# A change to a kernel

A Trainium2 kernel in Tile. Each change is traced through the code before it is run; then its result is given, and at the end why.

## The inputs

From the reference program:

~~~python
D_MODEL = 1024
BATCH = 1
SEQ = 1024
DEPTH = 2
DEC_BATCH = 8
DEC_SEQ = 1
PAST_LEN = 4096
PAGE_SIZE = 128
N_MIXERS = 2
N_META = 16
GLA_HEADS = 4
GLA_DK = D_MODEL // 2 // GLA_HEADS
GLA_DV = D_MODEL // GLA_HEADS
GLA_RANK = 16
GLA_TAU = 16.0
GLA_CHUNK = 64
GLA_IN = 2 * GLA_HEADS * GLA_DK + 2 * GLA_HEADS * GLA_DV + GLA_RANK
DIFF_HEADS = 8
DIFF_DH = D_MODEL // (2 * DIFF_HEADS)
DIFF_DV = 2 * DIFF_DH
DIFF_IN = 2 * (DIFF_HEADS * 2 * DIFF_DH) + DIFF_HEADS * DIFF_DV
ROT_DIM = DIFF_DH // 4
ROPE_THETA = 500000.0
Q_BLOCK = 128
D_FF = 4 * D_MODEL
LN_EPS = 1e-5
DEEPNORM_ALPHA = (2 * DEPTH) ** 0.25
DEEPNORM_BETA = (8 * DEPTH) ** -0.25
N_GLA_LAYERS = (DEPTH + 1) // 2
N_DIFF_LAYERS = DEPTH // 2
kernel_name = "gla_diffattn_hybrid_step"
F32 = jnp.float32
~~~

The reference program's inputs, by name, type and shape:

~~~text
x_prompt: float32 [1, 1024, 1024]
x_sample: float32 [8, 1, 1024]
state_gla: float32 [1, 8, 4, 128, 256]
cache_k: float32 [1, 320, 128, 8, 128]
cache_v: float32 [1, 320, 128, 8, 128]
page_table: int32 [8, 32]
meta_tokens: float32 [16, 1024]
gla_w_in: float32 [1, 1024, 3088]
gla_w_gate: float32 [1, 16, 512]
gla_b_gate: float32 [1, 512]
gla_norm: float32 [1, 256]
gla_w_out: float32 [1, 1024, 1024]
diff_w_in: float32 [1, 1024, 3072]
diff_lambda: float32 [1, 4, 64]
diff_norm: float32 [1, 128]
diff_w_out: float32 [1, 1024, 1024]
mlp_w1: float32 [2, 1024, 4096]
mlp_w2: float32 [2, 4096, 1024]
ln_mix_g: float32 [2, 1024]
ln_mix_b: float32 [2, 1024]
ln_mlp_g: float32 [2, 1024]
ln_mlp_b: float32 [2, 1024]
~~~

## The kernel

This version passes the check below. Parts that the changes do not touch are left out, as marked.

~~~python
import math
from contextlib import ExitStack, contextmanager, nullcontext
import numpy as np
import concourse.bass as bass
import concourse.tile as tile
from concourse import mybir
from concourse.bass import ds
from concourse._compat import with_exitstack
F32 = mybir.dt.float32
F32R = mybir.dt.float32r
U8 = mybir.dt.uint8
I32 = mybir.dt.int32
AF = mybir.ActivationFunctionType
ALU = mybir.AluOpType
AX = mybir.AxisListType
PSUM = bass.MemoryType.PSUM
DRAM = bass.MemoryType.DRAM
P = 128
D = 1024
T = 1024
NB = 8
NM = 16
NS = 8
TS = 32
GH = 4
FF = 4096
NPG = 32
ALPHA = 4.0 ** 0.25
EPS = 1e-5
NEG = -1e30
LAM_INIT = 0.8 - 0.6 * math.exp(-0.3)
PGB = 10
RUN = 4
HOLD = range(212, 228)
HTB = 1
LEVELS = (64, 32, 16, 8, 4, 2, 1)
ROPE_INV = 500000.0 ** (-np.arange(0, 16, 2, dtype=np.float64) / 16)
def _rope(pos):
    ang = pos.astype(np.float32)[:, None] * ROPE_INV.astype(np.float32)[None, :]
    c, s = np.cos(ang), np.sin(ang)
    return np.concatenate([c, c, -s, s], axis=1).astype(np.float32)
# ... lines 42 to 44 left out
    def put(name, a):
        a = np.asarray(a, np.float32).reshape(P, -1)
        at = sum(b.shape[1] for b in out)
        cols[name] = (at, at + a.shape[1])
        out.append(a)
# ... lines 50 to 63 left out
CF, CCOL, CM = _consts()
class Quad:
    def __init__(self, t):
        self.t = t
    def __getitem__(self, at):
        return self.t[2 * at[1] + at[2].start // 512]
class Halves:
    def __init__(self, t):
        self.t = t
    def __getitem__(self, at):
        p, k, s = at
        c = s.start // 512
        t = self.t[c]
        if isinstance(t, list):
            t, k = t[k // 4], k % 4
        return t[p, k, s.start - 512 * c : s.stop - 512 * c]
UP_W = {1: [(0, 0)], 2: [(0, 1)], 5: [(1, 0), (1, 1)], 6: ["run", (0, 0)], 4: [(1, 1)], 3: ["run", (0, 1)], 7: [(0, 0), (1, 0), "new"]}
UP_X = {1: [(0, 0)], 2: [(1, 0)], 5: [(0, 1), (0, 0)], 6: [(1, 1), "run"], 4: [(1, 0), "run"], 3: [(1, 1)], 7: [(0, 1), (1, 1)]}
DOWN_H = {1: [(0, 0)], 2: [(0, 1)], 5: [(1, 0), (1, 1)], 6: [(0, 0), "run"], 3: [(0, 1), "run"], 4: [(1, 1)], 7: [(1, 0), (0, 0)]}
DOWN_W = {1: [(0, 0)], 2: [(1, 0)], 5: [(0, 0), (0, 1)], 6: ["run", (1, 1)], 4: ["run", (1, 0)], 3: [(1, 1)], 7: [(1, 1), (0, 1), "new"]}
@with_exitstack
def hybrid_step(ctx, tc, A, dbg=None, upto=9):
    nc = tc.nc
    V, S, G, TE = nc.vector, nc.scalar, nc.gpsimd, nc.tensor
    dma = nc.sync.dma_start
    def bc(ap, shape, axis):
        return ap.unsqueeze(axis).broadcast_to(shape)
    cp = ctx.enter_context(tc.tile_pool(name="cp", bufs=1))
    wsp = ctx.enter_context(tc.tile_pool(name="wsp", bufs=2))
    wrp = ctx.enter_context(tc.tile_pool(name="wrp", bufs=2))
    banks = {}
    def open_banks(**counts):
        if banks:
            banks["stack"].close()
            banks.clear()
        banks["stack"] = ctx.enter_context(ExitStack())
        for name, n in counts.items():
            banks[name] = banks["stack"].enter_context(tc.tile_pool(name=name, bufs=n, space=PSUM, reuse_waits="tile"))
    open_banks(mm=3, ax=3, sm=2)
    def pairt():
        return banks["pr"].tile([P, 2, 512], F32, name="prt")
    def mmt():
        return banks["mm"].tile([P, 512], F32, name="mmt") if "mm" in banks else pairt()[:, 0]
    def axt():
        return banks["ax"].tile([P, 512], F32, name="axt")
    def smt():
        return banks["sm"].tile([P, 512], F32, name="smt")
    def cload(name, pool=cp):
        a, b = CCOL[name]
        t = pool.tile([P, b - a], F32, name="c_" + name)
        dma(t, A["cf"][:, a:b])
        return t
    dr = ctx.enter_context(tc.tile_pool(name="dr", bufs=1, space=DRAM))
    A["qs"] = dr.tile([NS, D], F32, name="qs")
    A["vs"] = dr.tile([NS, D], F32, name="vs")
    A["xres"] = dr.tile([T, D], F32, name="xres")
    A["sxd"] = dr.tile([P, NB, TS], F32, name="sxd")
    A["qd"] = dr.tile([T, D], F32, name="qd")
    A["srow"] = dr.tile([P, 512], F32, name="srow")
    ident = cload("ident")
    S.preload_act_table_set("natural_log_exp_and_others")
    TH = 512 + NS // 2
    def xh_part(c, i):
        return cp.tile([P, 4, TH], F32R, name="XH%d%d" % (c, i), tag="XH%d%d" % (c, i))
    XH = Halves([[xh_part(c, i) for i in range(2)] for c in range(2)])
    XL = Halves([cp.tile([P, NB, TH], F32R, name="XL%d" % c, tag="XL%d" % c) for c in range(2)])
    Y = cp.tile([P, 8192], F32, name="Y")
    Yt = Y.rearrange("p (t n) -> p t n", n=D)
    Yh = Y.rearrange("p (h t e) -> p h t e", h=GH, e=256)
    mhalf = cp.tile([P, 8], F32, name="mhalf")
    V.memset(mhalf, -0.5)
    lnp = cp.tile([P, 4, 2, NB], F32, name="lnp")
    def unit(n, *srcs):
        hi = wsp.tile([P, 2048], F32R, name="whi")
        lo = wsp.tile([P, 2048], F32R, name="wlo")
        at = 0
        for src in srcs:
            step = 512 // n
            for x in range(0, src.shape[1], step):
                raw = wrp.tile([P, 512], F32, name="raw")
# ... lines 144 to 149 left out
    def kunit(w, c0):
        return unit(256, w.rearrange("(k p) n -> p k n", p=P)[:, :, c0 : c0 + 256])
    def split(hi, lo, src, eng=V):
        S.copy(hi, src)
        return eng.tensor_tensor(lo, src, hi.bitcast(F32), op=ALU.subtract)
    def mm3(ps, ah, al, bh, bl, first, last):
        TE.matmul(ps, ah, bh, start=first, stop=False)
        TE.matmul(ps, ah, bl, start=False, stop=False)
        return TE.matmul(ps, al, bh, start=False, stop=last)
    p1 = ExitStack()
    gp = p1.enter_context(tc.tile_pool(name="gp", bufs=1))
    g2 = p1.enter_context(tc.tile_pool(name="g2", bufs=2))
    g8 = p1.enter_context(tc.tile_pool(name="g8", bufs=5))
    swp = p1.enter_context(tc.tile_pool(name="swp", bufs=2))
    spool = p1.enter_context(tc.tile_pool(name="spool", bufs=1))
    s2p = p1.enter_context(tc.tile_pool(name="s2p", bufs=2))
    def t2():
        return g8.tile([P, 512], F32, name="t2")
    def s4():
        return spool.tile([P, 1024], F32, name="s4")
    def s2():
        return s2p.tile([P, 512], F32, name="s2")
    def swt():
        return swp.tile([P, 2, D], F32, name="swt")
    def sload(src):
        t = swt()
        dma(t.rearrange("p k n -> p (k n)"), src)
        return t.rearrange("p k n -> p (k n)")
    def sload2(w, k, eng=None):
        t = swt()
        swl.append(dma(t, w[k * P : (k + 2) * P, :].rearrange("(k p) n -> p k n", p=P)).ins)
        return t
    swl = []
    sx = gp.tile([P, NB, TS], F32, name="sx")
    masks = gp.tile([P, 5, TS], U8, name="masks")
    Ats = [gp.tile([P, 4, P], F32, name="At%d" % i) for i in range(2)]
    for t in Ats:
        V.memset(t, 0.0)
    ones = gp.tile([P, P], F32, name="ones")
    V.memset(ones, 1.0)
    def x_in(c, j):
        cs = slice(256 * j, 256 * j + 256)
        dma(Yt[:, 4 * c : 4 * c + 4, cs], A["x_prompt"][0, 512 * c : 512 * c + 512, cs].rearrange("(t p) n -> p t n", p=P))
    wi = A["gla_w_in"][0]
    wir = wi.rearrange("(k p) n -> p k n", p=P)
    def qk_unit(h):
        return unit(P, *[wir[:, :, 512 * i + h * P : 512 * i + (h + 1) * P] for i in range(2)])
    qhi = wsp.tile([P, 2048], F32R, name="whi")
    qlo = wsp.tile([P, 2048], F32R, name="wlo")
    qraw = swt().rearrange("p a n -> p (a n)")
    def qk_first(half):
        for i in range(2):
            c = slice(1024 * i + 512 * half, 1024 * i + 512 * half + 512)
            dma(qraw[:, c].rearrange("p (k n) -> p k n", n=P), wir[:, 4 * half : 4 * half + 4, 512 * i : 512 * i + P])
            S.copy(qhi[:, c], qraw[:, c])
            G.tensor_tensor(qlo[:, c], qraw[:, c], qhi[:, c].bitcast(F32), op=ALU.subtract)
# ... lines 206 to 210 left out
    graw = gp.tile([P, NB, 16], F32, name="graw")
# ... lines 212 to 218 left out
    wg = gp.tile([48, 512], F32, name="wg")
# ... lines 220 to 223 left out
    def x_split(c, k):
        ps = axt()
        for i in range(4):
            TE.transpose(ps[:, i * P : (i + 1) * P], Yt[:, 4 * c + i, k * P : (k + 1) * P], ident)
        cs = slice(512 * c, 512 * c + 512)
        split(XH[:, k, cs], XL[:, k, cs], ps)
    gw = gp.tile([P, NB, 48], F32R, name="gw")
# ... lines 231 to 235 left out
    gT = gp.tile([48, 512], F32, name="gT")
    qk = {}
    def evict_qk(c, i, ps):
        t = g2.tile([P, 512], F32, name=("gq", "gk")[i])
        if i == 0:
            S.activation(t, ps, AF.Copy, scale=P ** -0.5)
        else:
            S.copy(t, ps)
        qk[c, i] = t
    def gate_low(c):
        ps = mmt()
        for k in range(NB):
            for i, x in enumerate((XH, XL)):
                TE.matmul(ps[:48, :], gw[:, k, :], x[:, k, 512 * c : 512 * c + 512], start=k + i == 0, stop=k + i == NB)
        ga, gb_, go = ps[32 * c : 32 * c + 16, :], ps[32 - 32 * c : 48 - 32 * c, :], gT[32 * c : 32 * c + 16, :]
        S.copy(go, gb_)
        V.tensor_tensor(go, go, ga, op=ALU.add)
# ... lines 253 to 287 left out
    bg = gp.tile([P, GH], F32, name="bg")
    V.tensor_copy(bg, ps[:, 64:68])
    gn = gp.tile([P, 2], F32, name="gn")
    V.tensor_copy(gn, ps[:, 68:70])
    def proj(h):
        hi, lo = qku if h == 0 else qk_unit(h)
        hv, lv = (w.rearrange("p (i k n) -> p i k n", i=2, n=P) for w in (hi, lo))
        for c in range(h == 0, 2):
            cs = slice(512 * c, 512 * c + 512)
            for i in range(2):
                ps = mmt()
                for k in range(NB):
                    mm3(ps, hv[:, i, k, :], lv[:, i, k, :], XH[:, k, cs], XL[:, k, cs], k == 0, k == NB - 1)
                evict_qk(c, i, ps)
                yield
        hi, lo = v0u if h == 0 else kunit(wi, 1024 + h * 256)
        hv, lv = (w.rearrange("p (k n) -> p k n", n=256) for w in (hi, lo))
        for c in range(2):
            for i2 in range(2):
                ps = mmt()
                for i in range(2):
                    t = 4 * c + 2 * i2 + i
                    for k in range(NB):
                        a = slice(t * P, (t + 1) * P)
                        mm3(ps[:, i * 256 : (i + 1) * 256], XH[:, k, a], XL[:, k, a], hv[:, k, :], lv[:, k, :], k == 0, k == NB - 1)
                S.copy(Yh[:, h, 4 * c + 2 * i2 : 4 * c + 2 * i2 + 2, :].rearrange("p i e -> p (i e)"), ps)
                yield
    def rstd_of(ssum, n, scale, pool):
        r = pool.tile([P, 8], F32, name="rstd")
        V.tensor_scalar(r[: ssum.shape[0], :n], ssum, scale, EPS, ALU.mult, ALU.add)
        G.tensor_tensor(r[: ssum.shape[0], :n], r[: ssum.shape[0], :n], mhalf[: ssum.shape[0], :n], op=ALU.pow)
        return r[: ssum.shape[0], :n]
    def log_gate(z, n, h):
        a = t2()[:, :n]
        S.activation(a, z, AF.Abs, bias=bg[:, h : h + 1])
        S.activation(a, a, AF.Exp, scale=-1.0)
        S.activation(a, a, AF.Ln, bias=1.0)
        m = t2()[:, :n]
        V.tensor_scalar(m, z, bg[:, h : h + 1], 0.0, ALU.add, ALU.min)
        V.tensor_tensor(m, m, a, op=ALU.subtract)
        return m
    def level(b, q, k, u, s, eng):
        sh = [P, b.shape[1] // (2 * s), 2 * s]
        bv = b.rearrange("p (n s) -> p n s", s=2 * s)
        uv = u.rearrange("p (n s) -> p n s", s=2 * s)
        V.tensor_tensor(uv, bv, bv[:, :, s - 1 : s].broadcast_to(sh), op=ALU.subtract)
        S.activation(uv[:, :, :s], uv[:, :, :s], AF.Exp, scale=-1.0 / 16)
        S.activation(uv[:, :, s:], uv[:, :, s:], AF.Exp, scale=1.0 / 16)
        kv = k.rearrange("p (n s) -> p n s", s=2 * s)
        qv = q.rearrange("p (n s) -> p n s", s=2 * s)
        eng.tensor_tensor(uv[:, :, :s], uv[:, :, :s], kv[:, :, :s], op=ALU.mult)
        eng.tensor_tensor(uv[:, :, s:], uv[:, :, s:], qv[:, :, s:], op=ALU.mult)
    gss = gp.tile([P, GH, 8], F32, name="gss")
    def gate_in(h, c):
        pg = axt()
        TE.matmul(pg, wg[32 * c : 32 * c + 16, h * P : (h + 1) * P], gT[32 * c : 32 * c + 16, :], start=True, stop=True)
        return pg
    def decays(h, c, pg, keep=None):
        q, k_ = qk[c, 0], qk[c, 1]
        m = log_gate(pg, 512, h)
        b = g2.tile([P, 512], F32, name="gb")
        for i in range(4):
            a = slice(i * P, (i + 1) * P)
            V.tensor_tensor_scan(b[:, a], ones, m[:, a], 0.0, ALU.mult, ALU.add)
        b4 = b.rearrange("p (i t) -> p i t", t=P)
        At = Ats[c]
        Ad = g2.tile([P, 4, TS], F32, name="gAd")
        def blocks(ps, left, right):
            for i in range(4):
                for x in range(0, P, TS):
                    a = slice(i * P + x, i * P + x + TS)
                    TE.matmul(ps[x : x + TS, i * TS : (i + 1) * TS], left[:, a], right[:, a], start=True, stop=True)
            return ps[:, :128].rearrange("p (i t) -> p i t", t=TS)
        V.tensor_tensor(Ad, blocks(axt(), k_, q), bc(diag, [P, 4, TS], 1), op=ALU.mult)
        for li, s in enumerate(LEVELS):
            u = t2()
            level(b, q, k_, u, s, V)
            ps = axt()
            if s < TS:
                V.copy_predicated(Ad, bc(masks[:, li - 2, :], [P, 4, TS], 1), blocks(ps, u, u))
                continue
            xs_ = (0, 32) if s == 64 else (0, 64)
            for i in range(4):
                for x in xs_:
                    y = 64 if s == 64 else x + TS
                    TE.matmul(ps[x : x + TS, i * s : (i + 1) * s], u[:, i * P + x : i * P + x + TS], u[:, i * P + y : i * P + y + s], start=True, stop=True)
            pv = ps[:, : 4 * s].rearrange("p (i t) -> p i t", i=4)
            if s == 64:
                S.copy(At[:64, :, 64:], pv[:64])
            else:
                for x in xs_:
                    S.copy(At[x : x + TS, :, x + TS : x + 2 * TS], pv[x : x + TS])
        for x in range(0, P, TS):
            V.tensor_copy(At[x : x + TS, :, x : x + TS], Ad[x : x + TS])
        qh = t2() if keep is None else keep[0]
        S.activation(qh, b, AF.Exp, scale=1.0 / 16)
        V.tensor_tensor(qh, qh, q, op=ALU.mult)
        kq = t2()
        V.tensor_tensor(kq.rearrange("p (i t) -> p i t", t=P), b4[:, :, P - 1 : P].broadcast_to([P, 4, P]), b4, op=ALU.subtract)
        S.activation(kq, kq, AF.Exp, scale=1.0 / 16)
        V.tensor_tensor(kq, kq, k_, op=ALU.mult)
        ps = axt()
        for i in range(4):
            a = slice(i * P, (i + 1) * P)
            TE.transpose(ps[:, a], kq[:, a], ident)
        kt = t2() if keep is None else keep[1]
        S.copy(kt, ps)
        eb = g2.tile([P, 4], F32, name="geb")
        S.activation(eb, b4[:, :, P - 1], AF.Exp, scale=1.0 / 16)
        return At, qh, kt, eb
    def advance(h, c, st, At, qh, kt, eb):
        v = Yh[:, h, 4 * c : 4 * c + 4, :]
        for i in range(4):
            a = slice(i * P, (i + 1) * P)
            ps = axt()
            TE.matmul(ps[:, :256], At[:, i, :], v[:, i, :], start=True, stop=False)
            TE.matmul(ps[:, :256], qh[:, a], st, start=False, stop=True)
            TE.matmul(ps[:, 256:], kt[:, a], v[:, i, :], start=True, stop=True)
            sn = g2.tile([P, 256], F32, name="gS")
            V.scalar_tensor_tensor(sn, st, eb[:, i : i + 1], ps[:, 256:], ALU.mult, ALU.add)
            st = sn
            t = 4 * c + i
            S.copy(Yh[:, h, t, :], ps[:, :256])
            S.activation(ps[:, :256], ps[:, :256], AF.Square, accum_out=gss[:, h, t : t + 1])
        return st
    def head_end(h, st):
        dma(A["gla_state_p"][0, 0, h], st)
        rr = rstd_of(gss[:, h, :], 8, 1.0 / 256, g2)
        G.tensor_tensor(Yh[:, h], Yh[:, h], bc(rr, [P, 8, 256], 2), op=ALU.mult)
    first = proj(0)
    parts = []
    def early(c):
        o = 2048 + 1024 * c
        parts.append(decays(0, c, gate_in(0, c), (Y[:, o : o + 512], Y[:, o + 512 : o + 1024])))
    early(0)
    pa, pb = smt(), smt()
    for k in range(NB):
# ... lines 425 to 427 left out
        if k % 2:
            next(first)
        if k == 3:
            early(1)
    for k in range(0, NB, 2):
        w = sload2(wi[:, 2048:3072], k)
        for i in range(2):
            for c in range(GH):
                TE.matmul(pb[c * TS : (c + 1) * TS, :256], sx[:, k + i, :], w[:, i, c * 256 : (c + 1) * 256], start=k + i == 0, stop=k + i == NB - 1)
        next(first, None)
    w_in = swl[-1]
    sqkv = s2()
# ... lines 440 to 444 left out
    sr = spool.tile([P, 256], F32, name="sr")
# ... lines 446 to 454 left out
    sgT = spool.tile([16, TS], F32, name="sgT")
# ... lines 456 to 459 left out
    sqk = spool.tile([P, 256], F32, name="sqk")
# ... lines 461 to 468 left out
    slg = spool.tile([P, GH, TS], F32, name="slg")
    sb = spool.tile([P, GH, TS], F32, name="sb")
# ... lines 471 to 474 left out
    kh = spool.tile([P, GH, TS], F32, name="kh")
# ... lines 476 to 485 left out
    SM = spool.tile([P, GH, 256], F32, name="SM")
# ... lines 487 to 496 left out
    sA = spool.tile([TS, GH, TS], F32, name="sA")
    V.memset(sA, 0.0)
    ps = smt()
    pv = ps[:TS, :128].rearrange("p (h t) -> p h t", t=TS)
    for h in range(GH):
        TE.matmul(pv[:, h, :], skT[:, h, :], sqT[:, h, :], start=True, stop=True)
    V.tensor_tensor(sA, pv, bc(ident[:TS, :TS], [TS, GH, TS], 1), op=ALU.mult)
    for s in (8, 4, 2, 1):
        u = t2()[:, :128]
        level(sb.rearrange("p h t -> p (h t)"), sqk[:, :128], sqk[:, 128:], u, s, V)
        ps = smt()
        pv = ps[:TS, :128].rearrange("p (h t) -> p h t", t=TS)
        uv = u.rearrange("p (h t) -> p h t", t=TS)
        for h in range(GH):
            TE.matmul(pv[:, h, :], uv[:, h, :], uv[:, h, :], start=True, stop=True)
        V.copy_predicated(sA[:NM, :, :NM], bc(masks[:NM, LEVELS.index(s) - 2, :NM], [NM, GH, NM], 1), pv[:NM, :, :NM])
    ses = spool.tile([P, GH, NS], F32, name="ses")
    S.activation(ses, slg[:, :, NM : NM + NS], AF.Exp, scale=1.0 / 16)
    qmk = s4().rearrange("p (h b t) -> p h b t", h=GH, b=NS)
    V.memset(qmk, 0.0)
    V.tensor_tensor(qmk.rearrange("p h b t -> p h (b t)")[:, :, NM : NM + (TS + 1) * (NS - 1) + 1 : TS + 1], sqT[:, :, NM : NM + NS], ses, op=ALU.mult)
    po = smt()
    for h in range(GH):
        TE.matmul(po[h * TS : (h + 1) * TS, :256], sA[:, h, :], sv[:, h * 256 : (h + 1) * 256], start=True, stop=False)
    st2 = spool.tile([P, 2, 1024], F32, name="st2")
    def slot(i):
        t = Y[:, 5120 + 1024 * i : 6144 + 1024 * i] if i < 3 else st2[:, i - 3, :]
        return t.rearrange("p (h e) -> p h e", e=256)
    def state_in(b, i):
        with tc.issue_after(w_in):
            dma(slot(i), A["state_gla"][0, b].rearrange("h d e -> d h e"))
    for b in range(NS):
        state_in(b, b % 5)
        for h in range(GH):
            TE.matmul(po[h * TS : (h + 1) * TS, :256], qmk[:, h, b, :], slot(b % 5)[:, h, :], start=False, stop=b == NS - 1)
    def state_updates():
        for n, (b, i) in enumerate(((5, 0), (6, 1), (7, 2), (3, 3), (4, 4), (0, 3), (1, 4), (2, 3))):
            stt = slot(i)
            if b < 3:
                state_in(b, i)
            vb = Y[:, 4096 + 1024 * (n % 2) : 5120 + 1024 * (n % 2)].rearrange("p (h e) -> p h e", e=256)
            dma(vb.rearrange("p h e -> p (h e)"), A["vs"][b : b + 1, :].broadcast_to([P, D]))
            G.tensor_tensor(vb, vb, bc(skT[:, :, NM + b], [P, GH, 256], 2), op=ALU.mult)
            for h in range(GH):
                V.scalar_tensor_tensor(stt[:, h, :], stt[:, h, :], ses[:, h, b : b + 1], vb[:, h, :], ALU.mult, ALU.add)
            dma(A["gla_state_s"][0, b].rearrange("h d e -> d h e"), stt)
    so = spool.tile([P, 256], F32, name="so")
    ssq = spool.tile([P, 1], F32, name="ssq")
    gnb = s2()[:, :256]
    dma(gnb, A["gla_norm"][0:1, :].broadcast_to([P, 256]))
    V.tensor_tensor(sr, sr, gnb, op=ALU.mult)
    V.tensor_copy(so, po[:, :256])
    S.activation(po[:, 256:], po[:, :256], AF.Square, accum_out=ssq)
    rr = rstd_of(ssq, 1, 1.0 / 256, spool)
    V.scalar_tensor_tensor(so, so, rr, sr, ALU.mult, ALU.mult)
    soT = spool.tile([P, NB, TS], F32, name="soT")
    ps = smt()
    for m in range(2):
        TE.transpose(ps[:, m * P : (m + 1) * P], so[:, m * P : (m + 1) * P], ident)
    V.tensor_copy(soT.rearrange("p (h m) t -> p m h t", m=2), ps[:, :256].rearrange("p (m h t) -> p m h t", m=2, h=GH))
    def s_rows(lhs, w, nk):
        ps = smt()
        for k in range(0, nk, 4):
            ts = [sload2(w, k), sload2(w, k + 2)]
            yield
            for j in (1, 0):
                for i in range(2):
                    for c in range(2):
                        o = (2 * i + c) * TS
                        TE.matmul(ps[o : o + TS, :], lhs[:, k + 2 * j + i, :], ts[j][:, i, c * 512 : (c + 1) * 512], start=k == 0 and j == 1, stop=k == nk - 4 and j == 0)
        return ps
    def s_cols(lhs, w, c0):
        ps = smt()
        for k in range(0, NB, 2):
            ts = [sload(w[x * P : (x + 1) * P, c0 : c0 + 2048]) for x in (k, k + 1)]
            yield
            for j in (1, 0):
                for c in range(4):
                    TE.matmul(ps[c * TS : (c + 1) * TS, :], lhs[:, k + j, :], ts[j][:, c * 512 : (c + 1) * 512], start=k == 0 and j == 1, stop=k == NB - 2 and j == 0)
        return ps
    def s_post(ps, ln, pool):
        sev = ps
        if pool is spool:
            sev = s2()
            V.tensor_copy(sev, ps)
        pt = smt()
        for j in range(4):
            TE.transpose(pt[:, j * P : (j + 1) * P], sev[:, j * P : (j + 1) * P], ident)
        pv = pt.rearrange("p (j q c t) -> p q c j t", j=4, q=2, c=2)
        z = pool.tile([P, NB, TS], F32, name="sz")
        for c in range(2):
            zc = z[:, 4 * c : 4 * c + 4, :]
            V.scalar_tensor_tensor(zc, sx[:, 4 * c : 4 * c + 4, :], ALPHA, pv[:, 0, c], ALU.mult, ALU.add)
            V.tensor_tensor(zc, zc, pv[:, 1, c], op=ALU.add)
        s_ln(z, ln, pool)
    def s_ln(z, ln, pool):
        s1 = pool.tile([P, TS], F32, name="ss1")
        V.tensor_reduce(s1, z.rearrange("p k t -> p t k"), op=ALU.add, axis=AX.X)
        pm = smt()
        TE.matmul(pm[:, :TS], inv, s1, start=True, stop=True)
        V.tensor_tensor(z, z, bc(pm[:, :TS], [P, NB, TS], 1), op=ALU.subtract)
        z2 = s2()[:, : NB * TS].rearrange("p (k t) -> p k t", t=TS)
        V.tensor_tensor(z2, z, z, op=ALU.mult)
        V.tensor_reduce(s1, z2.rearrange("p k t -> p t k"), op=ALU.add, axis=AX.X)
        pm = smt()
        TE.matmul(pm[:, :TS], inv, s1, start=True, stop=True)
        v = pool.tile([P, TS], F32, name="sv_")
        y = pool.tile([P, TS], F32, name="sy_")
        V.tensor_scalar(v, pm[:, :TS], EPS, None, ALU.add)
        S.activation(y, v, AF.Ln)
        S.activation(y, y, AF.Exp, scale=-0.5)
        V.tensor_tensor(v, v, y, op=ALU.mult)
        V.tensor_tensor(v, v, y, op=ALU.mult)
        V.tensor_scalar(v, v, -0.5, 1.5, ALU.mult, ALU.add)
        V.tensor_tensor(y, y, v, op=ALU.mult)
        V.tensor_tensor(z, z, bc(y, [P, NB, TS], 1), op=ALU.mult)
        V.tensor_tensor(z, z, bc(lnp[:, ln, 0, :], [P, NB, TS], 2), op=ALU.mult)
        V.tensor_tensor(sx, z, bc(lnp[:, ln, 1, :], [P, NB, TS], 2), op=ALU.add)
    def rope(dst, src, tab, n, tmp):
        c = bc(tab[:, 0:16], [P, n, 16], 1)
        V.tensor_tensor(dst[:, :, 0:16], src[:, :, 0:16], c, op=ALU.mult)
        V.tensor_tensor(tmp[:, :, 0:8], src[:, :, 8:16], bc(tab[:, 16:24], [P, n, 8], 1), op=ALU.mult)
        V.tensor_tensor(tmp[:, :, 8:16], src[:, :, 0:8], bc(tab[:, 24:32], [P, n, 8], 1), op=ALU.mult)
        V.tensor_tensor(dst[:, :, 0:16], dst[:, :, 0:16], tmp, op=ALU.add)
    wd = A["diff_w_in"][0]
    def small_tokens():
        s_post((yield from s_rows(soT, A["gla_w_out"][0], NB)), 0, spool)
        state_updates()
        shT = s4().rearrange("p (k t) -> p k t", t=TS)
        for half in range(2):
            ps = yield from s_cols(sx, A["mlp_w1"][0], half * 2048)
            r = s2()
            S.activation(r, ps, AF.Relu)
            V.tensor_tensor(r, r, r, op=ALU.mult)
            pt = smt()
            for j in range(4):
                TE.transpose(pt[:, j * P : (j + 1) * P], r[:, j * P : (j + 1) * P], ident)
            V.tensor_copy(shT[:, 16 * half : 16 * half + 16, :].rearrange("p (c j) t -> p c j t", j=4),
                          pt.rearrange("p (j c t) -> p c j t", j=4, c=4))
        s_post((yield from s_rows(shT, A["mlp_w2"][0], 32)), 1, spool)
        pa = yield from s_cols(sx, wd, 0)
        sqkr = s2()
        S.copy(sqkr, pa)
        tmp = s2()[:, :128].rearrange("p (n d) -> p n d", d=16)
        rope(sqkr.rearrange("p (n d) -> p n d", d=64), pa.rearrange("p (n d) -> p n d", d=64), srope, 8, tmp)
        pb = yield from s_rows(sx, wd[:, 2048:3072], NB)
        svv = s2()
        S.copy(svv[64:, :], pb[64:, :])
        S.copy(svv[:64, :], svv[64:, :])
        V.tensor_tensor(svv[:64, :], svv[:64, :], pb[:64, :], op=ALU.add)
        for c in range(2):
            hs = slice(4 * c, 4 * c + 4)
            o = 64 + c * TS
            f = lambda ap: ap.rearrange("t h d -> t (h d)")
            dma(f(A["k_rows_p"][0, 0, 0:NM, hs, :]), sqkr[o : o + NM, :])
            dma(f(A["k_rows_s"][0, :, 0, hs, :]), sqkr[o + NM : o + NM + NS, :])
            dma(f(A["v_rows_p"][0, 0, 0:NM, hs, :]), svv[c * TS : c * TS + NM, :])
            dma(f(A["v_rows_s"][0, :, 0, hs, :]), svv[c * TS + NM : c * TS + NM + NS, :])
            dma(A["qs"][:, c * 512 : (c + 1) * 512], sqkr[c * TS + NM : c * TS + NM + NS, :])
        dma(A["sxd"], sx)
    small = small_tokens()
    def deal():
        next(small, None)
    deal()
    for h in range(1, GH):
        for n, _ in enumerate(proj(h)):
            if n % 2:
                deal()
        st = SM[:, h, :]
        pgs = [gate_in(h, c) for c in range(2)]
        for c in range(2):
            parts = decays(h, c, pgs[c])
            deal()
            st = advance(h, c, st, *parts)
        head_end(h, st)
    fmv = Y.rearrange("p (h c m t) -> p h c m t", h=GH, c=2, m=2)
    for h in range(GH):
        hi, lo = kunit(wi, 2048 + h * 256)
        hv, lv = (w.rearrange("p (k n) -> p k n", n=256) for w in (hi, lo))
        silt = st2.rearrange("p k (c n) -> p k c n", c=2)
        for c in range(2):
            cs = slice(512 * c, 512 * c + 512)
            sil, pts = [], []
            for m in range(2):
                ps = mmt()
                for k in range(NB):
                    ms = slice(m * P, (m + 1) * P)
                    mm3(ps, hv[:, k, ms], lv[:, k, ms], XH[:, k, cs], XL[:, k, cs], k == 0, k == NB - 1)
                s_ = silt[:, m, c, :]
                act = S.activation(s_, ps, AF.Silu).ins
                sil.append(s_)
                pt = axt()
                for i in range(4):
                    TE.transpose(pt[:, i * P : (i + 1) * P], Yh[:, h, 4 * c + i, m * P : (m + 1) * P], ident)
                pts.append(pt)
            deal()
            for m in range(2):
                V.scalar_tensor_tensor(fmv[:, h, c, m, :], pts[m], gn[:, m : m + 1], sil[m], ALU.mult, ALU.mult)
    with tc.issue_after(act):
        S.preload_act_table_set("natural_log_exp_and_others")
    p1.close()
    if upto == 1:
        return dbg(locals())
    kp = ctx.enter_context(tc.tile_pool(name="kp", bufs=1))
    de = ExitStack()
    dp = de.enter_context(tc.tile_pool(name="dp", bufs=1))
    dp2 = de.enter_context(tc.tile_pool(name="dp2", bufs=2))
    pgp = de.enter_context(tc.tile_pool(name="pgp", bufs=PGB))
    bg_at = [10 ** 7]
    @contextmanager
    def background():
        at = tc.cur_priority
        tc.cur_priority = bg_at[0]
        yield
        bg_at[0] = tc.cur_priority
        tc.cur_priority = at
    ptab = dp.tile([NS, NPG], I32, name="ptab")
    dma(ptab, A["page_table"])
    lamv = kp.tile([P, 2], F32, name="lamv")
    lpt = pgp.tile([P, D], F32, name="pg")
    dma(lpt[:, :256], A["diff_lambda"][0].rearrange("a d -> (a d)").unsqueeze(0).broadcast_to([P, 256]))
    lv = lpt[:, :256].rearrange("p (i j d) -> p i j d", i=2, j=2)
    V.tensor_tensor(lpt[:, 256:384].rearrange("p (i d) -> p i d", d=64), lv[:, :, 0, :], lv[:, :, 1, :], op=ALU.mult)
    V.tensor_reduce(lamv, lpt[:, 256:384].rearrange("p (i d) -> p i d", d=64), op=ALU.add, axis=AX.X)
    S.activation(lamv, lamv, AF.Exp)
    V.tensor_tensor(lamv[:, 1:2], lamv[:, 1:2], lamv[:, 0:1], op=ALU.subtract)
    V.tensor_scalar(lamv[:, 1:2], lamv[:, 1:2], LAM_INIT, None, ALU.subtract)
    V.memset(lamv[:, 0:1], 1.0)
    gathers = []
    def page(cache, b, n):
        with tc.issue_after(gathers[-4]) if len(gathers) > 3 else nullcontext():
            r = nc.sync.value_load(ptab[b : b + 1, n : n + 1], min_val=0, max_val=A["cache_k"].shape[1] - 1)
        t = pgp.tile([P, D], F32, name="pg")
        gathers.append(dma(t, A[cache][0, ds(r, 1)].rearrange("a p h d -> (a p) (h d)")).ins)
        return t
    other = cload("other", dp)
    own = dp.tile([NS, 16], F32, name="own")
    qk8 = [pgp.tile([P, D], F32, name="pg")[:NS, :] for i in range(2)]
    dma(qk8[0], A["qs"])
    dma(qk8[1], A["k_rows_s"][0, :, 0].rearrange("b h d -> b (h d)"))
    V.tensor_tensor(qk8[0], qk8[0], qk8[1], op=ALU.mult)
    V.tensor_reduce(own, qk8[0].rearrange("p (h d) -> p h d", d=64), op=ALU.add, axis=AX.X)
    one1 = kp.tile([P, 1], F32, name="one")
    V.memset(one1, 1.0)
    one = one1.broadcast_to([P, P])
    oT = kp.tile([P, 8, NS], F32, name="oT")
    def k_start(b):
        sc = dp2.tile([P, NPG + 1, 16], F32, name="sc")
        qb = dp.tile([P, D], F32, name="qb")
        with background():
            dma(qb, A["qs"][b : b + 1, :].broadcast_to([P, D]))
            V.memset(sc[:, NPG, :], NEG)
            V.tensor_scalar(sc[:NS, NPG, :], own, other[:NS, b : b + 1], None, ALU.add)
        return sc, qb
    def k_page(b, n, sc, qb):
        with background():
            pg = page("cache_k", b, n)
            eng, after = (G, steps_g) if n % 4 == 3 else (V, steps_v)
            with tc.issue_after(after[-1]) if (b == 0 and n < 24 and after) or HOLD.start <= NPG * b + n < NPG * (HOLD.start // NPG + 1) else nullcontext():
                eng.tensor_tensor(pg, pg, qb, op=ALU.mult)
            return V.tensor_reduce(sc[:, n, :], pg.rearrange("p (h d) -> p h d", d=64), op=ALU.add, axis=AX.X).ins
    def soft(sc):
        mx = dp.tile([P, 16], F32, name="mx")
# ... lines 760 to 762 left out
        m1 = dp.tile([16, 1], F32, name="m1")
# ... lines 764 to 771 left out
        cf = dp.tile([P, 16], F32, name="cf")
# ... lines 773 to 779 left out
    def v_load(b, n):
        with background():
            if n < NPG:
                return page("cache_v", b, n)
            pg = pgp.tile([P, D], F32, name="pg")
            G.memset(pg[:32], 0.0)
            dma(pg[:NS], A["v_rows_s"][0, :, 0].rearrange("b h d -> b (h d)"))
            return pg
    def v_pages(pages, w, acc, behind):
        for n, pg in pages:
            r = slice(0, P if n < NPG else 32)
            for i in range(4):
                m = TE.matmul(acc[i * TS : i * TS + 16, :256], w[r, n, :], pg[r, i * 256 : (i + 1) * 256], start=n == 0, stop=n == NPG).ins
                if behind is not None:
                    tc.add_manual_dep(m, behind.name, mybir.DependencyInfo(mybir.DependencyClass.NoSync, mybir.DependencyReason.DATA), reason="order")
                    behind = None
    def v_end(b, acc):
        ev = pgp.tile([P, D], F32, name="pg")[:, :256]
        G.memset(ev, 0.0)
        for i in range(4):
            S.copy(ev[i * TS : i * TS + 16, :], acc[i * TS : i * TS + 16, :256])
        pt = smt()
        for j in range(2):
            TE.transpose(pt[:, j * P : (j + 1) * P], ev[:, j * P : (j + 1) * P], ident)
        for j in range(2):
            V.tensor_copy(oT[:, j : 8 : 2, b], pt[:, 130 * j : 130 * j + 36 * 3 + 1 : 36])
    def decode():
        ks = None
        for b in range(NS + 1):
# ... lines 809 to 815 left out
            for n in range(NPG):
                if b == 0 or NPG * b + n in HOLD:
                    yield b
                if b < NS:
                    k = k_page(b, n, *ks)
# ... lines 821 to 834 left out
    def w_out(w, scaled, side=None):
        units = {}
        n = 0
        for u, c in ((0, 0), (1, 0), (0, 1), (1, 1), (2, 0), (3, 0), (2, 1), (3, 1)):
# ... lines 839 to 841 left out
            for i2 in range(2):
# ... lines 843 to 854 left out
                if side and (n == 4 if scaled else n < 12):
                    next(side)
                n += 1
                if u % 2:
                    for t in (t0, t0 + 1):
                        yield t, u // 2
    def ln_stats(pool):
        st = pool.tile([P, 8, 2, 6], F32, name="bst")
        mv = pool.tile([P, 8, 2], F32, name="bmv")
        rs = pool.tile([P, 2, 8], F32, name="brs")
        return st, mv, rs
# ... lines 866 to 905 left out
    def alpha_row(v, op):
        for j in range(4):
            hs = slice(256 * j, 256 * j + 256)
            r = ht.tile([P, 256], F32, name="ht")
            dma(r, v[:, hs].broadcast_to([P, 256]))
            for t in (0, 4):
# ... lines 912 to 915 left out
                else:
                    V.scalar_tensor_tensor(y, rb, ALPHA, y, ALU.mult, ALU.add)
            yield j
    def mlp(side):
        w1, w2 = A["mlp_w1"][0], A["mlp_w2"][0]
        for g in range(8):
# ... lines 922 to 940 left out
            elif g < 5:
                next(beta)
            us = [None, None]
            if g < 7:
# ... lines 945 to 947 left out
            for n, (u, t) in enumerate(order):
# ... lines 949 to 957 left out
                if g == 0 and n % 2 == 0:
                    next(side, None)
                if g == 7:
                    yield t, u
            if g == 0:
                next(x for x in side if x)
    e = ExitStack()
    hp = e.enter_context(tc.tile_pool(name="hp", bufs=1))
    ht = e.enter_context(tc.tile_pool(name="ht", bufs=HTB))
    HH = hp.tile([P, 4, T], F32R, name="HH")
    HL = hp.tile([P, 4, T], F32R, name="HL")
# ... lines 969 to 978 left out
    rp = e.enter_context(tc.tile_pool(name="rp", bufs=1))
    qt = e.enter_context(tc.tile_pool(name="qt", bufs=3))
    ht = e.enter_context(tc.tile_pool(name="qht", bufs=2))
    gs = kp.tile([P, 1], F32, name="gs")
# ... lines 983 to 987 left out
    rqp = er.enter_context(tc.tile_pool(name="rqp", bufs=2, side="right"))
    def load_qk(h):
        raw = rqp.tile([P, 2, 8, P], F32, name="rqk")
        km = rqp.tile([NM, P], F32, name="rkm")
        kr = A["k_rows_p"][0, 0, :, h, :]
        dma(km, kr[:NM])
        dma(raw[:, 0], kr[NM:].rearrange("(t p) d -> p t d", p=P))
        dma(raw[:, 1], qd[:, h * P : (h + 1) * P].rearrange("(t p) d -> p t d", p=P))
        return raw, km
    def prep(h, raw, km):
# ... lines 998 to 1004 left out
        for x, (hi, lo), at, c in ((kx, ks, NM, 0), (kx, ks, NM, 1), (qx, qs, 0, 1), (qx, qs, 0, 0)):
# ... lines 1006 to 1009 left out
            split(hi[:, cs], lo[:, cs], ps)
            yield ks, qs
    units, outs = {}, []
    for u, t2_ in ((u, t) for u in range(12) for t in range(4)):
# ... lines 1014 to 1025 left out
        o = qt.tile([P, 2, 256], F32, name="qo")
# ... lines 1027 to 1029 left out
        if u < 8:
            tmp = qt.tile([P, 2, 4, 16], F32, name="qr")
# ... lines 1032 to 1043 left out
        dma(dst.rearrange("(i p) n -> p i n", p=P), o)
        next(paged, None)
        if (u, t2_) == (3, 3):
            with tc.issue_after(steps_v[-1]):
# ... lines 1048 to 1060 left out
    a1 = e.enter_context(tc.tile_pool(name="a1", bufs=1, reuse_waits="tile"))
    a2 = e.enter_context(tc.tile_pool(name="a2", bufs=4, reuse_waits="tile"))
    a3 = e.enter_context(tc.tile_pool(name="a3", bufs=6, reuse_waits="tile"))
    scp = e.enter_context(tc.tile_pool(name="scp", bufs=5, reuse_waits="tile"))
    CW = 448
    cm = a1.tile([P, CW], F32, name="cmask")
# ... lines 1067 to 1069 left out
    oss = a1.tile([P, 8, 8], F32, name="oss")
    ls = a1.tile([P, 8, 8, 2], F32, name="ls")
    vms = [a1.tile([P, P], F32, name="vm%d" % i) for i in range(2)]
    for x in vms:
        G.memset(x, 0.0)
    xa = [cp.tile([P, 4 * TH], F32, name="XA%d" % c, tag="XH%d1" % c) for c in range(2)]
    def load_v(h):
        vr = A["v_rows_p"][0, 0, :, h, :]
        vx = xa[h % 2][:, :1024].rearrange("p (t d) -> p t d", d=P)
        vm = vms[h % 2]
        dma(vm[:NM], vr[:NM])
        dma(vx, vr[NM:].rearrange("(t p) d -> p t d", p=P))
        return vm, vx
    def front(h, t, ks, qs):
        W = NM + P * (t + 1)
# ... lines 1085 to 1087 left out
        sc_ = scp.tile([P, 2, NM + T], F32, name="as")
        st = a3.tile([P, 2, 2], F32, name="ast")
# ... lines 1090 to 1109 left out
    def back(t, sc_, out, vm, vx):
        keys = [(0, vm)] + [(NM + j * P, vx[:, j, :]) for j in range(t + 1)]
        ats = []
        for j0 in range(0, t + 2, 4):
# ... lines 1114 to 1118 left out
            at = a3.tile([P, 4, P], F32, name="aT")
# ... lines 1120 to 1124 left out
    def o_norm(ts, hs):
        n, m = ts.stop - ts.start, hs.stop - hs.start
        r = a2.tile([P, 8, 2], F32, name="orr")[:, :n, :m]
        l0 = ls[:, ts, hs, 0]
        V.scalar_tensor_tensor(r, l0, EPS, l0, ALU.mult, ALU.mult)
        V.scalar_tensor_tensor(r, oss[:, ts, hs], 1.0 / P, r, ALU.mult, ALU.add)
        G.tensor_tensor(r, r, bc(mhalf[:, :n], [P, n, m], 2), op=ALU.pow)
        for x in range(0, n, 4 // m if n > 4 else n):
            a = slice(ts.start + x, ts.start + x + (4 // m if n > 4 else n))
            V.tensor_tensor(Yd[:, a, hs], Yd[:, a, hs], bc(r[:, a.start - ts.start : a.stop - ts.start], [P, a.stop - a.start, m, P], 3), op=ALU.mult)
    def o_fm(h, c):
        cs = slice(512 * c, 512 * c + 512)
        ps = axt()
        for i in range(4):
            TE.transpose(ps[:, i * P : (i + 1) * P], Yt[:, 4 * c + i, h * P : (h + 1) * P], ident)
        S.activation(XH[:, h, cs], ps, AF.Copy, scale=gs)
        V.scalar_tensor_tensor(XL[:, h, cs], ps, gs, XH[:, h, cs].bitcast(F32), ALU.mult, ALU.subtract)
    open_banks(pr=2, ax=2, sm=2)
    oq = a1.tile([P, 8, NS], F32, name="zoq")
# ... lines 1144 to 1149 left out
    def samples_rows():
# ... lines 1151 to 1154 left out
        def rows(k):
            t = a1.tile([P, D], F32, name="sw%d" % (k % 2))
            dma(t, wd_[k * P : (k + 1) * P, :])
            return t
        ws = [rows(0), rows(1)]
        yield
        ps = smt()
        for k in range(0, NB, 2):
# ... lines 1163 to 1166 left out
            if k + 2 < NB:
                ws += [rows(k + 2), rows(k + 3)]
                yield
        sev = xa[0][:, 1280:1792]
        S.copy(sev, ps)
        dma(A["srow"], sev)
        yield
    srows = samples_rows()
    heads, vals, todo = {0: head}, {0: load_v(0)}, []
    steps = [(h, n, t) for h in range(8) for n, t in enumerate((3, 2, 1, 0, 7, 6, 5, 4) if h == 7 else (7, 1, 5, 3, 6, 0, 4, 2))]
    for step in steps + [None] * 0:
        if step:
            h, n, t = step
            if h < 7:
                if n == 0:
                    nxt = prep(h + 1, *raws[h + 1])
                for _ in range((1, 1, 2)[n] if n < 3 else 0):
                    heads[h + 1] = next(nxt)
                if n == 3:
                    vals[h + 1] = load_v(h + 1)
                elif n == 5 and h < 6:
                    raws.append(load_qk(h + 2))
            if h == 3 and n == 7 or h == 4 and n < 4:
                next(srows)
            todo.append((step, front(h, t, *heads[h])))
        if step and len(todo) <= 0:
# ... lines 1193 to 1198 left out
        if n % 4 == 3:
            ts = (slice(0, 4), slice(4, 8))[n // 4] if h == 7 else slice(t % 2, 8, 2)
            S.copy(Yd[:, ts, h], po.rearrange("p (t e) -> p t e", e=P))
            for i in range(4):
                x = po[:, i * P : (i + 1) * P]
                j = ts.start + i * (ts.step or 1)
                S.activation(x, x, AF.Square, accum_out=oss[:, j, h : h + 1])
        if n == 3 and h == 7:
# ... lines 1207 to 1222 left out
    hp = e.enter_context(tc.tile_pool(name="hp", bufs=1))
    ht = e.enter_context(tc.tile_pool(name="ht", bufs=HTB))
    rwp = e.enter_context(tc.tile_pool(name="rwp", bufs=5))
# ... lines 1226 to 1228 left out
    CH = TH // 2
    HF = hp.tile([P, NB, 2, TH], F32, name="HF")
    RX = hp.tile([P, 4 * TH], F32, name="RX")
    RW = hp.tile([P, 4, 512], F32, name="RW")
    RP = hp.tile([P, 4, 512], F32, name="RP")
    grow = RP[:, 0:2, :].rearrange("p a n -> p (a n)")
    dma(grow, A["ln_mix_g"][1:2].broadcast_to([P, D]))
    XR = []
    def xr(c):
        if c == len(XR):
            XR.append(cp.tile([P, NB, TH], F32, name="XR%d" % c, tag="XL%d" % c))
        return XR[c]
    sx = hp.tile([P, NB, TS], F32, name="sx")
    dma(sx, A["sxd"])
    inv = cload("inv", hp)
    def rawt():
        return rwp.tile([P, 512], F32, name="rw")
    def sload2(w, k):
        t = [rawt() for i in range(4)]
        for i in range(4):
            dma(t[i], w[(k + i // 2) * P : (k + i // 2 + 1) * P, i % 2 * 512 : (i % 2 + 1) * 512])
        return Quad(t)
    spare = []
    def s2():
        if spare:
            spare.append(spare.pop(0))
            return spare[-1]
        return rawt()
    def samples():
        sev = s2()
        dma(sev, A["srow"])
        s_post(sev, 2, hp)
        yield
    stats = ln_stats(hp)
    normalize(w_out(A["diff_w_out"][0], True, samples()), stats, lambda c: to_fm(c, 2, xr))
# ... lines 1264 to 1268 left out
    hs = hp.tile([P, NB, TS], F32, name="hs")
    V.memset(hs, 0.0)
    acc = [smt(), smt()]
    XF = [xr(c).rearrange("p k n -> p (k n)") for c in range(2)]
    fg, fb = (XF[1][:, 1024 * i : 1024 * (i + 1)] for i in range(2))
    def last(t, mv, rs):
        y, out = Yt[:, t, :], A["y_prompt"][0, t * P : (t + 1) * P, :]
        if t not in (2, 3):
            V.tensor_tensor(y, y, fg, op=ALU.mult)
            nc.gpsimd.dma_start(out, y, accum_op=ALU.add)
            return
        for h in range(2):
            c = slice(512 * h, 512 * h + 512)
            V.scalar_tensor_tensor(y[:, c], y[:, c], mv[:, t, 0:1], fg[:, c], ALU.subtract, ALU.mult)
            V.scalar_tensor_tensor(y[:, c], y[:, c], rs[:, 0, t : t + 1], fb[:, c], ALU.mult, ALU.add)
            dma(out[:, c], y[:, c])
    def samples_out():
        z = hp.tile([P, NB, TS], F32, name="sz")
# ... lines 1287 to 1326 left out
    def weight_operand(terms, quarter, side=None):
        hi, lo = (wsp.tile([P, 2048], F32R, name=n).rearrange("p (k n) -> p k n", n=512) for n in ("whi", "wlo"))
        run = terms[0] == "run"
        own = []
        def src(q, k):
            w, r0, c0 = quarter(*q)
            return w[r0 + k * P : r0 + (k + 1) * P, c0 : c0 + 512]
        for k in range(4):
            if run or (len(terms) > 1 and terms[-1] != "new"):
                t = RW[:, k, :]
            else:
                count[1] += 1
                t = wrp.tile([P, 512], F32, name="raw") if count[1] % 7 in (0, 3) else rawt()
# ... lines 1340 to 1354 left out
    def operands(g, up, i):
        if up:
            left = weight_operand(UP_W[i], lambda h, k: (w1, 512 * k, 1024 * g + 512 * h))
            right = chip_operand(UP_X[i], lambda k, c: xr(c)[:, 4 * k : 4 * k + 4, :], TH, RX)
            return left, right
        def beside(k, t):
            r, u = beside.quarter
            TE.matmul(acc[u][k * TS : (k + 1) * TS, :], hs[:, 4 * r + k, :], t, start=g == 0 and i in (1, 3), stop=g == 3 and r == 1)
        beside.quarter = ({1: (0, 0), 3: (1, 1), 7: (0, 1), 2: (1, 0)} if g < 3 else {1: (0, 0), 5: (0, 1), 6: (1, 0), 7: (1, 1)}).get(i)
        left = chip_operand(DOWN_H[i], lambda c, k: HF[:, 4 * k : 4 * k + 4, c, :512], 512, XF[0][:, : 4 * TH] if g == 3 and i == 7 else RX)
        right = weight_operand(DOWN_W[i], lambda k, u: (w2, 1024 * g + 512 * k, 512 * u), beside if beside.quarter else None)
        return left, right
    def hidden(h, c, m):
        x = HF[:, 4 * h + m, c, :]
        S.activation(x, x, AF.Relu)
        S.activation(x, x, AF.Square)
        S.copy(hs[:, 4 * h + m, 4 * c : 4 * c + 4], x[:, 512:])
# ... lines 1372 to 1399 left out
    DOWN = {1: [(0, 0)], 6: [(0, 1)], 7: [(1, 1), (1, 0)], 4: [(1, 0)], 5: [(1, 1), (0, 1)], 3: [(0, 1)], 2: [(0, 0)]}
# ... lines 1401 to 1405 left out
        def add(out, x, y, op=ALU.add):
            steps_v.append(V.tensor_tensor(out, x, y, op=op).ins)
# ... lines 1408 to 1417 left out
    def mlp1():
# ... lines 1419 to 1424 left out
        for at, (g, up, i) in enumerate(seq):
            now = nxt
            if not up and i == 1:
                if g == 0:
                    beta = alpha_row(A["ln_mix_b"][1:2], ALU.add)
                else:
                    for _ in range(2):
                        next(beta, None)
            for t in range(4):
                if t == 2 and at + 1 < len(seq):
# ... lines 1435 to 1449 left out
                if g == 3:
                    for c, u in {7: [(1, 1)], 4: [(1, 0)], 3: [(0, 1)], 2: [(0, 0)]}.get(i, ()):
                        yield 4 * c + t, u
            if g == 3 and not up and i == 7:
                samples_out()
# ... lines 1455 to 1465 left out
_INS = ["x_prompt", "x_sample", "state_gla", "cache_k", "cache_v", "page_table", "meta_tokens", "gla_w_in", "gla_w_gate",
        "gla_b_gate", "gla_norm", "gla_w_out", "diff_w_in", "diff_lambda", "diff_norm", "diff_w_out", "mlp_w1", "mlp_w2",
        "ln_mix_g", "ln_mix_b", "ln_mlp_g", "ln_mlp_b"]
_OUTS = [("y_prompt", (1, T, D)), ("y_sample", (NS, 1, D)), ("gla_state_p", (1, 1, GH, P, 256)), ("gla_state_s", (1, NS, GH, P, 256)),
         ("k_rows_p", (1, 1, NM + T, 8, P)), ("v_rows_p", (1, 1, NM + T, 8, P)), ("k_rows_s", (1, NS, 1, 8, P)), ("v_rows_s", (1, NS, 1, 8, P))]
def kernel(**inputs):
# ... lines 1472 to 1478 left out
    for name, a in arrays.items():
        A[name[3:]] = nc.dram_tensor(name, a.shape, mybir.dt.from_np(a.dtype), kind="ExternalInput").ap()
    for name, shape in _OUTS:
        A[name] = nc.dram_tensor("out_" + name, shape, F32, kind="ExternalOutput").ap()
# ... lines 1483 to 1487 left out
~~~

## The check

Each version is built for the chip and then run in the instruction-level simulator with its race detector on. The run must end, and the outputs must be finite and agree with the reference within bounds. A version can fail by a data race, a semaphore race, a deadlock, NaN or inf, wrong values, a read of memory that it has not written, or a refusal by the build. The simulator fills memory that was never written with NaN and refuses most reads of bytes that still belong to an earlier tile. Tile gives a tile its slot at its first write; tiles of one tag take their slots in the order in which the code first writes them, while other ready work may be reordered; a deadlock over slots is found when the kernel is built.

## Change 1, to the kernel above

~~~diff
--- before.py
+++ after.py
@@ -540,6 +540,7 @@
             for h in range(GH):
                 V.scalar_tensor_tensor(stt[:, h, :], stt[:, h, :], ses[:, h, b : b + 1], vb[:, h, :], ALU.mult, ALU.add)
             dma(A["gla_state_s"][0, b].rearrange("h d e -> d h e"), stt)
+            yield
     so = spool.tile([P, 256], F32, name="so")
     ssq = spool.tile([P, 1], F32, name="ssq")
     gnb = s2()[:, :256]
@@ -621,7 +622,6 @@
     wd = A["diff_w_in"][0]
     def small_tokens():
         s_post((yield from s_rows(soT, A["gla_w_out"][0], NB)), 0, spool)
-        state_updates()
         shT = s4().rearrange("p (k t) -> p k t", t=TS)
         for half in range(2):
             ps = yield from s_cols(sx, A["mlp_w1"][0], half * 2048)
@@ -654,19 +654,21 @@
             dma(f(A["v_rows_s"][0, :, 0, hs, :]), svv[c * TS + NM : c * TS + NM + NS, :])
             dma(A["qs"][:, c * 512 : (c + 1) * 512], sqkr[c * TS + NM : c * TS + NM + NS, :])
         dma(A["sxd"], sx)
-    small = small_tokens()
+    small, updates = small_tokens(), state_updates()
     def deal():
         next(small, None)
     deal()
     for h in range(1, GH):
         for n, _ in enumerate(proj(h)):
+            next(updates, None)
             if n % 2:
                 deal()
         st = SM[:, h, :]
         pgs = [gate_in(h, c) for c in range(2)]
         for c in range(2):
             parts = decays(h, c, pgs[c])
-            deal()
+            if c:
+                deal()
             st = advance(h, c, st, *parts)
         head_end(h, st)
     fmv = Y.rearrange("p (h c m t) -> p h c m t", h=GH, c=2, m=2)
~~~

### Trace

1. Hunks in order.
 - `state_updates` gains `yield` at the end of each trip, so it becomes a generator. It touches `Y` columns 4096:8192, `st2`, `skT`, `ses` and DRAM `vs`.
 - `small_tokens` loses its call `state_updates()`.
 - `small, updates = small_tokens(), state_updates()` creates both generators.
 - The `proj(h)` loop gains `next(updates, None)` on each trip.
 - `deal()` between `decays` and `advance` now runs only when `c` is 1.

2. Do all eight updates get issued? For h = 1, `range(h == 0, 2)` is 0, 1. The first part of `proj` yields 2 x 2 = 4 times and the second part (c, i2) yields 4 more. That makes 8 calls of `next(updates, None)` in head 1 alone. Call 1 runs (5, 0), call 2 runs (6, 1), call 5 runs (4, 4) and call 8 runs (2, 3), ending with its output dma. The count is exactly 8; the remaining 16 calls return None. All the updates are issued.

3. Are the updates' bytes overwritten too early? Slots 0 to 2 are `Y` 5120:8192, and `vb` alternates between 4096:5120 and 5120:6144. `proj(1)` copies into `Yh[:, 1]`, which is 2048:4096, so it is disjoint. `proj(2)` writes 4096:6144 and `proj(3)` writes 6144:8192, both after all eight trips in program order, and Tile tracks WAR on these. At n = 1, `vb` lands on slot 0, whose state 5 was stored by the dma of n = 0. The ordering closes that.

4. Do the slots hold the right samples? `state_in(b, b % 5)` leaves 5, 6, 7, 3, 4 in slots 0 to 4, which the first five tuples name. Samples 0, 1, 2 are reloaded by `if b < 3` into slots 3, 4, 3, after those slots' earlier stores. `silt`, the next user of `st2`, comes in the `fmv` loop, after all of this. No tile is allocated by the updates, so no tag rotation changes there.

5. How many resumptions does `small_tokens` need? `s_rows` yields once per k in steps of 4, and `s_cols` once per k in steps of 2 up to `NB` = 8.
 - `gla_w_out`, nk = 8: 2.
 - `mlp_w1`, two halves of 4: 8.
 - `mlp_w2`, nk = 32: 8.
 - `s_cols(sx, wd, 0)`: 4.
 - `s_rows(sx, wd[:, 2048:3072], NB)`: 2.
 The sum is 24 yields. The 24th `next` only reaches the 24th yield; a 25th is needed to run the code behind it.

6. How many does it get? Before the change: 1 initial, 3 heads x (4 for odd n, plus 2) = 18, and 4 x 2 = 8 in the `fmv` loop, so 27. That covers 25 with two to spare. After the change: 1 + 3 x (4 + 1) + 8 = 24. The generator stops suspended at the second yield of the last `s_rows`, one short.

7. Is there another drain? From `small, updates =` through `p1.close()` every line is printed, and the only resumption is `next(small, None)` inside `deal`. After `p1.close()` the lines run on, all printed, as far as the decode setup; none resumes `small`.

8. What is skipped? The last group of four matmul rows, the `svv` copies, the dmas to `k_rows_p` rows 0:16, `k_rows_s`, `v_rows_p` rows 0:16 and `v_rows_s`, the dma into `A["qs"]`, and `dma(A["sxd"], sx)`.

9. Who reads those bytes? In the decode setup, `dma(qk8[0], A["qs"])` reads the DRAM tile `qs`, whose only printed writer is the skipped line; the next line reads `k_rows_s`, also unwritten. `k_start` broadcasts `A["qs"]` for every sample, and `dma(sx, A["sxd"])` later reads another tile without a writer. The simulator's unwritten memory is NaN, so even a tolerated read would carry NaN into `own` and the scores.

10. Remaining places. The weights loaded just before the suspended yield sit unread in `swp`, which `p1.close()` releases; that adds no fault before step 9. Left-out bodies such as `decode` come after the first bad read and cannot supply `qs` ahead of it.

11. Weighing. The moved updates hold up. The missing 25th resumption is certain on every schedule, since it is Python control flow at build time. The first consequence is a read of the never-written `qs`; NaN in outputs is the follow-on, and a build-time complaint about a tile without a writer is a lesser possibility. The forecast is a failure by reading unwritten memory.

Verdict before the run: it reads memory that it has not written, or goes out of bounds (chance of passing: 3 in 100).

### Result

The version produced NaN or inf.

~~~text
NonfiniteError: qs_75 has 131072 nan elements, 100%
~~~

## Trying a fix

Steps 6 and 8 found it: 24 resumptions where 25 are needed leave `qs` unwritten. The 131072 elements are 128 x 1024, the broadcast read in `k_start`, not the 8 x 1024 read of step 9. A drain after the last loop keeps the new dealing.

~~~diff
--- before.py
+++ after.py
@@ -695,4 +695,6 @@
             for m in range(2):
                 V.scalar_tensor_tensor(fmv[:, h, c, m, :], pts[m], gn[:, m : m + 1], sil[m], ALU.mult, ALU.mult)
+    for _ in small:
+        pass
     with tc.issue_after(act):
         S.preload_act_table_set("natural_log_exp_and_others")
~~~

The drain performs the 25th resumption, so the last matmul group and the writes of `qs`, `sxd` and the row outputs are traced before `p1.close()` and before their readers. It allocates one more `s2` tile, `svv`, whose pool is still open, and no new weight tiles. The updates already finish all eight trips. The remaining risk is a fault in the later order of the small-token work that the NaN hid; this looks slight. Chance of passing: 91 in 100.

The patched version passed the check.

The pass confirms that the missing resumption was the fault and that no second fault lay behind it in the check; the patched version was not run on a chip. The patch cures the fault and keeps the change whole. It gives up dealing the tail among the `fmv` steps: the tail is now issued behind them. One more `deal()` in the head loop would by the count do too. That the message reports the read in `k_start` is likely, not proven, and step 9 names that broadcast as well as the smaller read.

## Why change 1 failed

The rule comes from the code: `small_tokens` runs only as far as it is resumed, and no line after a missing resumption is issued. Before the change the 27 calls left two to spare, and no line drained the generator, so that margin alone protected the tail. A chip would be harmed too: `qs`, `sxd`, rows 0:16 of `k_rows_p` and `v_rows_p`, and all of `k_rows_s` and `v_rows_s` would hold whatever memory held.

The trace in hindsight. Steps 5 and 6 decided it, and the recount agrees. Step 2's eight updates in head 1 and step 4's order of samples in the slots also recount, and the patched version passed with them unchanged. Step 11's forecast named the wrong class: the run reported NaN, not a refused read of unwritten memory. Step 9 foresaw NaN from `qs`; step 11 put it in outputs as a follow-on, while the message reports it in `qs` itself. The result also settles that the missing write is not caught at build, a lesser possibility in step 11. Step 10 put the first bad read ahead of `decode`, which holds in the order of the code; the size in the message points to the broadcast in `k_start`, so in time it likely does not.

To carry over. When a change removes calls that resume a generator, or adds yields to it, count its yields against the calls that it gets: running the code behind the last yield takes one call more than there are yields, unless a drain follows.
